# A change to a kernel

A Trainium2 kernel in Tile. Each change is traced through the code before it is run; then its result is given, and at the end why.

## The inputs

From the reference program:

~~~python
D_MODEL = 1024
BATCH = 1
SEQ = 256
DEPTH = 1
GRID_W = 64
CTX_LEN = 256
HEAD_DIM = 64
ATTN_HEADS = 8
ATTN_KV_HEADS = 2
GQA_GROUP = ATTN_HEADS // ATTN_KV_HEADS
RET_HEADS = 8
ATTN_WIDTH = ATTN_HEADS * HEAD_DIM
KV_WIDTH = ATTN_KV_HEADS * HEAD_DIM
RET_WIDTH = RET_HEADS * HEAD_DIM
MIX_WIDTH = ATTN_WIDTH + RET_WIDTH
IN_PROJ_WIDTH = ATTN_WIDTH + 2 * KV_WIDTH + 4 * RET_WIDTH
SPLITS = (ATTN_WIDTH, ATTN_WIDTH + KV_WIDTH, ATTN_WIDTH + 2 * KV_WIDTH,
          ATTN_WIDTH + 2 * KV_WIDTH + RET_WIDTH, ATTN_WIDTH + 2 * KV_WIDTH + 2 * RET_WIDTH,
          ATTN_WIDTH + 2 * KV_WIDTH + 3 * RET_WIDTH)
FFN_HIDDEN = -(-8 * D_MODEL // (3 * 256)) * 256
N_MOD = 6
QBLOCK = 128
RET_CHUNK = 128
ROPE_BASE = 10000.0
ATTN_SCALE = HEAD_DIM ** -0.5
EPS = 1e-6
D_MIX = D_MODEL
HGRN_W = D_MIX // 2
CONV_W = D_MIX - HGRN_W
HGRN_HEADS = 4
HGRN_DV = HGRN_W // HGRN_HEADS
HGRN_DK = 128
HGRN_F = HGRN_HEADS * HGRN_DK
CONV_GROUPS = 8
CONV_K = 3
CHUNK = 64
def setup_inputs(seed=0):
    out = dict(first_inputs(seed))
    for name, value in second_inputs(seed + 1).items():
        if name != "x":
            out[name + "_2"] = value
    return out
def setup_inputs(seed=0):
    import zlib
    import numpy as np
    out = dict(_drawn_inputs(seed))
    spreads = {}
    factors = {'g_post_mix': 2.733,
     'g_post_ffn': 2.841,
     'q_norm_g': 8.0,
     'k_norm_g': 8.0,
     'ffn1_norm_2': 5.902,
     'mix_norm_2': 2.919,
     'lb_param_2': 8.0,
     'hgrn_out_norm_2': 8.0,
     'xattn_norm_2': 8.0,
     'mem_norm_2': 8.0,
     'ffn2_norm_2': 24.046,
     'final_norm_2': 8.085}
    for name, (base, spread) in spreads.items():
        noise = np.random.default_rng([zlib.crc32(name.encode()), seed]).standard_normal(out[name].shape)
        drawn = base * np.exp(spread * noise) if base else spread * noise
        out[name] = __import__('jax').numpy.asarray(drawn.astype(out[name].dtype))
    for name, factor in factors.items():
        out[name] = (out[name] * factor).astype(out[name].dtype)
    return out
~~~

## The kernel

This version passes the check below. Parts that the changes do not touch are left out, as marked.

~~~python
from contextlib import ExitStack
import numpy as np
import concourse.bass as bass
import concourse.tile as tile
from concourse import mybir
from concourse._compat import with_exitstack
F32 = mybir.dt.float32
F32R = mybir.dt.float32r
U32 = mybir.dt.uint32
I32 = mybir.dt.int32
ACTF = mybir.ActivationFunctionType
ALU = mybir.AluOpType
AXX = mybir.AxisListType.X
P = 128
D = 1024
KT = D // P
FF = 2816
NCH = FF // 256
EPS = 1e-6
RING = 8
RAWS = 4
LOOK = 3
AHEAD = 3
COLS = {}
_n = 0
for _name, _w in (("b_mod", 48), ("g_pre_mix", 8), ("g_pre_ffn", 8), ("ffn1_norm_2", 8), ("mix_norm_2", 8),
                  ("xattn_norm_2", 8), ("mem_norm_2", 8), ("ffn2_norm_2", 8), ("c", 8), ("c_ctx", 8),
                  ("lb_param_2", 8), ("conv_w_2", 12)):
    COLS[_name] = _n
    _n += _w
NCOL = _n
ROWS = {}
_n = 0
# ... lines 34 to 38 left out
NROW = _n
K_ID = 0
K_COS = 128
K_SIN = K_COS + 128
K_POS = K_SIN + 128
NKEEP = K_POS + 8
NDIFF = 4 * P
NMASK = 7 * 128
NCONST = NKEEP + NDIFF + NMASK
# ... lines 48 to 73 left out
class Costed:
    def __init__(self, pe):
        self.pe = pe
        self.spent = 0.0
    def matmul(self, out, lhsT, rhs, start, stop):
        n = 1
        for d in rhs.shape[1:]:
            n *= d
        self.spent += n / 2400.0 * (1 if rhs.dtype == F32R else 4) + 0.003
        self.pe.matmul(out=out, lhsT=lhsT, rhs=rhs, start=start, stop=stop)
    def transpose(self, out, in_, ident):
        self.spent += 0.11
        self.pe.transpose(out, in_, ident)
@with_exitstack
def blocks_kernel(ctx: ExitStack, tc: tile.TileContext, a, out):
# ... lines 89 to 93 left out
    const = ctx.enter_context(tc.tile_pool(name="const", bufs=1))
    wp = ctx.enter_context(tc.tile_pool(name="wp", bufs=1))
    sp = ctx.enter_context(tc.tile_pool(name="sp", bufs=1))
    ps = ctx.enter_context(tc.tile_pool(name="ps", bufs=1, space=bass.MemoryType.PSUM))
    serial = [0]
    def nm(base):
        serial[0] += 1
        return f"{base}{serial[0]}"
    def k4(shape=(P, D), dt=F32):
        return sp.tile(list(shape), dt, tag="k4", bufs=7, name=nm("k4_"))
    def kr(shape=(P, D), dt=F32):
        return sp.tile(list(shape), dt, tag="row", bufs=2, name=nm("row_"))
    def km(shape=(P, D), dt=F32):
        return sp.tile(list(shape), dt, tag="macc", bufs=2, name=nm("macc_"))
    def k2(shape=(P, 512), dt=F32):
        return sp.tile(list(shape), dt, tag="k2", bufs=12, name=nm("k2_"))
    def k1(shape=(P, 256), dt=F32):
        return sp.tile(list(shape), dt, tag="k1", bufs=4, name=nm("k1_"))
    def kh(shape=(P, 2, P), dt=F32R):
        return sp.tile(list(shape), dt, tag="kh", bufs=6, name=nm("kh_"))
    def sm(n):
        return sp.tile([P, n], F32, tag="sm", bufs=32, name=nm("sm_"), padded_shape=[P, 16])
    def pmm(shape=(P, 512)):
        return ps.tile(list(shape), F32, tag="mm", bufs=2, name=nm("mm_"))
    def ptp(shape=(P, 4, P)):
        return ps.tile(list(shape), F32, tag="tp", bufs=2, name=nm("tp_"))
    def pacc(shape=(P, 512)):
        return ps.tile(list(shape), F32, tag="acc", bufs=4, name=nm("acc_"))
    keep = const.tile([P, NKEEP], F32, name="keep")
    cols = const.tile([P, NCOL], F32, name="cols")
    small = const.tile([P, 144], F32, name="small")
    ident = keep[:, K_ID:K_ID + P]
    x_res = {t: const.tile([P, D], F32, name=f"x_{t}") for t in "AB"}
    ktm = const.tile([P, 8, 256], F32, name="ktm")
    vm = const.tile([P, 2, D], F32, name="vm")
    ones = const.tile([P, P], F32, name="ones")
    def col(name, j):
        o = COLS[name] + j
        return cols[:, o:o + 1]
    def row_src(name):
        o, w = ROWS[name]
        return a["rows"][o:o + w].partition_broadcast(P)
    order = []
    at = {"dma": 0, "use": 0, "cur": -1, "raw": 0, "live": 0, "look": LOOK}
    class Unit:
        def __init__(self, shape, parts, uses, kind="split"):
            self.shape, self.parts, self.uses, self.kind = shape, parts, uses, kind
            self.ok = False
            self.index = len(order)
            order.append(self)
        def load(self):
            if self.parts is None:
                return
            raw = wp.tile([P, 1024], F32, tag="raw", bufs=RAWS, name=nm("raw_"))
            self.raw = raw.rearrange("p (a b) -> p a b", a=self.shape[0])
            for c0, c1, src in self.parts:
                nc.sync.dma_start(out=self.raw[:, :, c0:c1], in_=src)
        def prepare(self):
            if self.kind == "split":
                hi = wp.tile([P, 1024], F32R, tag="hi", bufs=RING, name=nm("hi_"))
                lo = wp.tile([P, 1024], F32R, tag="lo", bufs=RING, name=nm("lo_"))
                self.hi, self.lo = (z.rearrange("p (a b) -> p a b", a=self.shape[0]) for z in (hi, lo))
                act(out=self.hi, in_=self.raw, func=ACTF.Copy)
                dve.tensor_tensor(out=self.lo, in0=self.raw, in1=self.hi, op=ALU.subtract)
            elif self.kind != "plain":
                self.kind(self)
            self.ok = True
        def get(self):
            assert self.ok
            at["cur"] = max(at["cur"], self.index)
            self.uses -= 1
            if self.uses == 0:
                if self.kind == "split":
                    at["live"] -= 1
                else:
                    at["raw"] -= 1
            return (self.hi, self.lo) if self.kind == "split" else self.raw
    def prefetch():
        while True:
            moved = False
            if at["dma"] < len(order) and (order[at["dma"]].parts is None or at["raw"] < RAWS):
                u = order[at["dma"]]
                u.load()
                at["raw"] += u.parts is not None
                at["dma"] += 1
                moved = True
            if at["use"] < at["dma"] and at["use"] <= at["cur"] + at["look"]:
                u = order[at["use"]]
                if u.kind != "split" or at["live"] < RING:
                    u.prepare()
                    if u.kind == "split":
                        at["live"] += 1
                    if u.kind != "plain" and u.parts is not None:
                        at["raw"] -= 1
                    if u.kind not in ("plain", "split"):
                        at["cur"] = max(at["cur"], u.index) if at["cur"] == u.index - 1 else at["cur"]
                        skipped.add(u.index)
                    at["use"] += 1
                    moved = True
            while at["cur"] + 1 in skipped:
                at["cur"] += 1
            if not moved:
                return
    skipped = set()
    def w_unit(w, r0, kt, c0, width, uses, kind="split"):
        src = w[r0:r0 + kt * P, c0:c0 + width].rearrange("(k p) c -> p k c", p=P)
        return Unit((kt, width), [(0, width, src)], uses, kind)
    clock = [0.0]
    def drive(*gens):
        threads = [[g, 0.0, None] for g in gens]
        idle = 0
        while threads:
            prefetch()
            can = [th for th in threads if th[1] <= clock[0] + 1e-6 and (th[2] is None or th[2].ok)]
            strict = [th for th in can if th[2] is None or th[2].index <= at["cur"]
                      or at["use"] > min(th[2].index + AHEAD, len(order) - 1)]
            can = strict or can
            if can:
                th = can[0]
            else:
                later = [th[1] for th in threads if th[2] is None or th[2].ok]
                assert later, "every thread waits for a unit"
                clock[0] = max(clock[0], min(later))
                continue
            before = pe.spent
            try:
                delay, need = next(th[0])
            except StopIteration:
                threads.remove(th)
                continue
            finally:
                clock[0] += pe.spent - before
            idle = 0 if pe.spent > before else idle + 1
            at["look"] = LOOK + idle // 12
            assert idle < 20000, ("no thread goes on", at, [(th[0].__name__, th[0].gi_frame.f_lineno,
                                  th[2] and (th[2].index, th[2].ok)) for th in threads])
            th[1], th[2] = clock[0] + delay, need
    def until(cond):
        while not cond():
            yield 0.2, None
    def mm3(o, lh, ll, rh, rl, start, stop):
        pe.matmul(out=o, lhsT=lh, rhs=rh, start=start, stop=False)
        pe.matmul(out=o, lhsT=lh, rhs=rl, start=False, stop=False)
        pe.matmul(out=o, lhsT=ll, rhs=rh, start=False, stop=stop)
    def rstd_of(ss, width, n=1):
        v, u, q = sm(n), sm(n), sm(n)
        dve.tensor_scalar(out=v, in0=ss, scalar1=1.0 / width, scalar2=EPS, op0=ALU.mult, op1=ALU.add)
        dve.tensor_scalar(out=u.bitcast(I32), in0=v.bitcast(I32), scalar1=-0.5, scalar2=float(0x5F3759DF),
                          op0=ALU.mult, op1=ALU.add)
        for beta in (3.0, 12.0, 768.0):
            if n == 1:
                dve.scalar_tensor_tensor(out=q, in0=u, scalar=u, in1=v, op0=ALU.mult, op1=ALU.mult)
            else:
                dve.tensor_tensor(out=q, in0=u, in1=u, op=ALU.mult)
                dve.tensor_tensor(out=q, in0=q, in1=v, op=ALU.mult)
            dve.scalar_tensor_tensor(out=u, in0=q, scalar=beta, in1=u, op0=ALU.subtract, op1=ALU.mult)
        dve.tensor_scalar(out=u, in0=u, scalar1=-1.0 / 8192, scalar2=None, op0=ALU.mult)
        return u
    def square_sum(x):
        junk = k4()
        ss = sm(1)
        act(out=junk, in_=x, func=ACTF.Square, accum_out=ss)
        return ss
    def rms(x):
        return rstd_of(square_sum(x), D)
    def t_bank(src, b, m=4):
        t = ptp()
        for j in range(m):
            pe.transpose(t[:, j, :], src[:, (b + j) * P:(b + j + 1) * P], ident)
        return t
    def split_cols(hi, lo, gname, t, b):
        for j in range(4):
            act(out=hi[:, b + j, :], in_=t[:, j, :], func=ACTF.Copy, scale=col(gname, b + j))
        for j in range(4):
            dve.scalar_tensor_tensor(out=lo[:, b + j, :], in0=t[:, j, :], scalar=col(gname, b + j),
                                     in1=hi[:, b + j, :], op0=ALU.mult, op1=ALU.subtract)
    def split_plain(hi, lo, t, b, m=4):
        act(out=hi[:, b:b + m, :], in_=t[:, 0:m, :], func=ACTF.Copy)
        dve.tensor_tensor(out=lo[:, b:b + m, :], in0=t[:, 0:m, :], in1=hi[:, b:b + m, :], op=ALU.subtract)
    def xt_pair():
        return k4((P, 8, P), F32R), k4((P, 8, P), F32R)
    def xj_pair(dt=F32R):
        return tuple(sp.tile([P, 8, 256], dt, tag=f"xj{i}", bufs=1, name=nm(f"xj{i}_")) for i in range(2))
    def bc3(v, n, w):
        return v.unsqueeze(2).to_broadcast([P, n, w])
    def flat(v):
        return v.rearrange("p a b -> p (a b)")
    w_mod, w_in, w_out, wkv = a["w_mod"][0], a["w_in"][0], a["w_out"][0], a["w_kv_mem_2"][0]
    w_in2 = a["w_in_2"][0]
    accs = {}
    done = set()
    x_in = {}
    def mod_unit(j, kt):
        def consume(u):
            for c in ((0, 1) if j < 2 else (0,)):
                s = csil[:, 8 * c + kt:8 * c + kt + 1]
                if kt == 0:
                    accs[j, c] = km()
                    dve.tensor_scalar(out=accs[j, c], in0=u.raw[:, 0, :], scalar1=s, scalar2=None, op0=ALU.mult)
                else:
                    dve.scalar_tensor_tensor(out=accs[j, c], in0=u.raw[:, 0, :], scalar=s, in1=accs[j, c],
                                             op0=ALU.mult, op1=ALU.add)
            if kt == 7:
                done.add(("sum", j))
        Unit((1, D), [(0, D, w_mod[kt * P:(kt + 1) * P, j * D:(j + 1) * D])], 1, consume)
    def load_x(t):
        def consume(u):
            i = "ABCD".index(t)
            src = a["x"] if t in "AB" else a["ctx"]
            x_in[t] = x_res[t] if t in "AB" else k4()
            nc.sync.dma_start(out=x_in[t], in_=src[0, (i % 2) * P:(i % 2 + 1) * P, :])
        Unit(None, None, 1, consume)
    mods = [(j, kt) for j in range(6) for kt in range(8)]
    def some_mod(n=1):
        for _ in range(n):
            if mods:
                mod_unit(*mods.pop(0))
    u_vm, u_km = [], []
    for kt in range(8):
        u_vm.append(w_unit(wkv, kt * P, 1, D, D, 1, "plain"))
        some_mod()
    for j in range(8):
        u_km.append(w_unit(wkv, 0, 8, j * P, P, 1))
        some_mod()
        if j % 2 == 1:
            load_x("CDAB"[j // 2])
    def group(c0, uses):
        g = []
        for i in range(4):
            g.append(w_unit(w_in, 256 * i, 2, c0, 512, uses))
            some_mod()
        return g
    u_kv = [w_unit(w_in, 512 * i, 4, 512, 256, 4) for i in range(2)]
    u_qa, u_kr, u_vr, u_qr, u_gr = group(0, 2), group(1280, 4), group(1792, 4), group(768, 2), group(2304, 2)
    def units8(w, rows=range(8), mod=False):
        g = []
        for i in rows:
            g.append(w_unit(w, P * i, 1, 0, D, 2))
            if mod and len(mods) > 8:
                some_mod()
        return g
    def ffn_units(parts_in, w_down):
        gu, dn = [], [None] * NCH
        def down(c):
            dn[c] = [w_unit(w_down, 256 * c + P * k, 1, 0, D, 2) for k in range(2)]
        for c in range(NCH):
            quad = []
            for i in range(4):
                r = slice(256 * i, 256 * (i + 1))
                parts = []
                for q, (w, off) in enumerate(parts_in):
                    src = w[r, off + 256 * c:off + 256 * (c + 1)].rearrange("(k p) c -> p k c", p=P)
                    parts.append((256 * q, 256 * (q + 1), src))
                quad.append(Unit((2, 512), parts, 2))
            gu.append(quad)
            some_mod()
            if c > 0:
                down(c - 1)
        down(NCH - 1)
        return gu, dn
    def units2(c0):
        return [[w_unit(w_in2, 0, 8, c0 + 256 * i + P * b, P, 1) for b in range(2)] for i in range(2)]
    u_out = units8(w_out, mod=True)
    f0 = ffn_units([(a["w_ffn_in"][0], 0), (a["w_ffn_in"][0], FF)], a["w_ffn_out"][0])
    f1 = ffn_units([(a["ffn1_gate_2"][0], 0), (a["ffn1_up_2"][0], 0)], a["ffn1_down_2"][0])
    u_zi = [w_unit(w_in2, 256 * i, 2, 1024, 512, 2) for i in range(4)]
    u_zg = [w_unit(w_in2, 256 * i, 2, 1536, 512, 2) for i in range(4)]
    u_zf, u_zq, u_zc, u_zu, u_zb = units2(512), units2(0), units2(2560), units2(3072), units2(2048)
    u_out2 = units8(a["w_out_2"][0], (4, 5, 6, 7, 0, 1, 2, 3))
# ... lines 363 to 365 left out
    nc.scalar.dma_start(out=cols, in_=a["cols"])
    mem_t = [k4() for _ in range(2)]
    for i in range(2):
        nc.sync.dma_start(out=mem_t[i], in_=a["mem_2"][0, i * P:(i + 1) * P, :])
    nc.scalar.dma_start(out=keep, in_=a["consts"][:, 0:NKEEP])
    o0 = ROWS["q_norm_g"][0]
    nc.scalar.dma_start(out=small, in_=a["rows"][o0:o0 + 144].partition_broadcast(P))
    pool.memset(ones, 1.0)
    csil = const.tile([P, 16], F32, name="csil")
    act(out=csil, in_=cols[:, COLS["c"]:COLS["c"] + 16], func=ACTF.Silu)
    modc = const.tile([P, 6, 2, 8], F32, name="modc")
    xt, xsT = {}, {}
    mh, ml = xj_pair()
    m32, mem_ss = [], sm(2)
    for i in range(2):
        m = k4((P, 8, P))
        m32.append(m)
        for b in (0, 4):
            t = t_bank(mem_t[i], b)
            for j in range(4):
                g = col("mem_norm_2", b + j)
                if j < 2:
                    act(out=m[:, b + j, :], in_=t[:, j, :], func=ACTF.Copy, scale=g)
                else:
                    dve.tensor_scalar(out=m[:, b + j, :], in0=t[:, j, :], scalar1=g, scalar2=None, op0=ALU.mult)
    for i in range(2):
        act(out=k4(), in_=mem_t[i], func=ACTF.Square, accum_out=mem_ss[:, i:i + 1])
        c = slice(i * P, (i + 1) * P)
        act(out=mh[:, :, c], in_=m32[i], func=ACTF.Copy)
        dve.tensor_tensor(out=ml[:, :, c], in0=m32[i], in1=mh[:, :, c], op=ALU.subtract)
    mem_r = rstd_of(mem_ss, D, 2)
    def memory():
        acc = [[pacc() for _ in range(2)] for _ in range(2)]
        for kt in range(8):
            yield 0, u_vm[kt]
            w = u_vm[kt].get()
            for i in range(2):
                for h in range(2):
                    s = slice(h * 512, (h + 1) * 512)
                    pe.matmul(out=acc[i][h], lhsT=m32[i][:, kt, :], rhs=w[:, 0, s], start=(kt == 0), stop=(kt == 7))
        rows = k1((P, 2, P))
        for i in range(2):
            for h in range(2):
                act(out=vm[:, i, h * 512:(h + 1) * 512], in_=acc[i][h], func=ACTF.Copy, scale=mem_r[:, i:i + 1])
            pool.tensor_scalar(out=rows[:, i, :], in0=ident, scalar1=mem_r[:, i:i + 1], scalar2=None, op0=ALU.mult)
        yield 0, u_km[0]
        t = ptp((P, 256))
        pe.matmul(out=t, lhsT=ones, rhs=flat(rows), start=True, stop=True)
        rbc = k1()
        act(out=rbc, in_=t, func=ACTF.Copy)
        for j in range(8):
            yield 0, u_km[j]
            hi, lo = u_km[j].get()
            if j % 2 == 0:
                t = pmm((P, 2, 256))
            for k in range(8):
                mm3(t[:, j % 2, :], hi[:, k, :], lo[:, k, :], mh[:, k, :], ml[:, k, :], k == 0, k == 7)
            if j % 2 == 1:
                dve.tensor_tensor(out=ktm[:, j - 1:j + 1, :], in0=t, in1=rbc.unsqueeze(1).to_broadcast([P, 2, 256]),
                                  op=ALU.mult)
        done.add("memory")
    def inputs():
        for t in "CDAB":
            yield from until(lambda: t in x_in)
            ss = square_sum(x_in[t])
            yield 0, None
            r = rstd_of(ss, D)
            xs = k4()
            act(out=xs, in_=x_in[t], func=ACTF.Copy, scale=r)
            yield 4, None
            y = k4((P, 8, P))
            for b in (0, 4):
                tb = t_bank(xs, b)
                act(out=y[:, b:b + 4, :], in_=tb, func=ACTF.Copy)
                yield 0.5, None
            xsT[t] = y
    def mod_cols(j):
        for c in ((0, 1) if j < 2 else (0,)):
            acc = accs.pop((j, c))
            t = ptp((P, 8))
            for k in range(8):
                pe.matmul(out=t[:, k:k + 1], lhsT=acc[:, k * P:(k + 1) * P], rhs=ones[:, 0:1], start=True, stop=True)
            b = cols[:, COLS["b_mod"] + 8 * j:COLS["b_mod"] + 8 * j + 8]
            dve.tensor_tensor(out=modc[:, j, c, :], in0=t, in1=b, op=ALU.add)
    def mod_scale(j, gname):
        for c in ((0, 1) if j < 2 else (0,)):
            g = cols[:, COLS[gname]:COLS[gname] + 8]
            dve.scalar_tensor_tensor(out=modc[:, j, c, :], in0=modc[:, j, c, :], scalar=1.0, in1=g,
                                     op0=ALU.add, op1=ALU.mult)
    gtg = {}
    def mod_row(j, name, bname, gname):
        acc = accs.pop((j, 0))
        b = km()
        nc.scalar.dma_start(out=b, in_=row_src(bname))
        g = kr()
        nc.scalar.dma_start(out=g, in_=row_src(gname))
        yield 2.5, None
        for h in range(2):
            s = slice(h * 512, (h + 1) * 512)
            t = ptp((P, 512))
            pe.matmul(out=t, lhsT=ones, rhs=acc[:, s], start=True, stop=True)
            dve.tensor_tensor(out=b[:, s], in0=t, in1=b[:, s], op=ALU.add)
            dve.tensor_tensor(out=g[:, s], in0=g[:, s], in1=b[:, s], op=ALU.mult)
            yield 0, None
        gtg[name] = g
    def modulation():
        for j in range(6):
            yield from until(lambda: ("sum", j) in done)
            if j == 2:
                yield from mod_row(2, "m", "b_gt_m", "g_post_mix")
# ... lines 476 to 483 left out
    mod_thread = modulation()
    def modulated(hi, lo, src, j, c, b):
        y = k2((P, 4, P))
        for i in range(4):
            s1, s2 = modc[:, j + 1, c, b + i:b + i + 1], modc[:, j, c, b + i:b + i + 1]
            dve.tensor_scalar(out=y[:, i, :], in0=src[:, i, :], scalar1=s1, scalar2=s2, op0=ALU.mult, op1=ALU.add)
        act(out=hi[:, b:b + 4, :], in_=y, func=ACTF.Copy)
        dve.tensor_tensor(out=lo[:, b:b + 4, :], in0=y, in1=hi[:, b:b + 4, :], op=ALU.subtract)
    lg = const.tile([P, 16], F32, name="lg")
    dec = const.tile([P, 8, 8], F32, name="dec")
    rope = const.tile([P, 3, 2, 2, 64], F32, name="rope")
    lb = const.tile([P, 3, 4], F32, name="lb")
    def small_tables():
# ... lines 497 to 525 left out
        dve.tensor_scalar(out=lb[:, 1, :], in0=lb[:, 0, :], scalar1=-1.0, scalar2=1.0, op0=ALU.mult, op1=ALU.add)
    def tables(kind, i):
        if kind == "r":
            return keep[:, K_COS + 64 * i:K_COS + 64 * i + 64], keep[:, K_SIN + 64 * i:K_SIN + 64 * i + 64]
        return rope[:, kind, i, 0, :], rope[:, kind, i, 1, :]
    def do_rope(dst, src, n, kind, i):
        t1, t2 = tables(kind, i)
        tmp = k2((P, n, 64))
        def bc(t, w):
            return t.unsqueeze(1).to_broadcast([P, n, w])
        dve.tensor_tensor(out=dst, in0=src, in1=bc(t1, 64), op=ALU.mult)
        dve.tensor_tensor(out=tmp[:, :, 0:32], in0=src[:, :, 32:64], in1=bc(t2[:, 0:32], 32), op=ALU.mult)
        dve.tensor_tensor(out=tmp[:, :, 32:64], in0=src[:, :, 0:32], in1=bc(t2[:, 32:64], 32), op=ALU.mult)
        dve.tensor_tensor(out=dst, in0=dst, in1=tmp, op=ALU.add)
    def head_squares(ss, src, n, width):
        sq = k2((P, n, width))
        act(out=sq, in_=src, func=ACTF.Square)
        dve.tensor_reduce(out=ss, in_=sq, axis=AXX, op=ALU.add)
    st = {}
    def proj(t, units, width, delay=0):
        o = pacc((P, width))
        kt = 0
        for u in units:
            yield delay, u
            delay = 0
            hi, lo = u.get()
            for k in range(u.shape[0]):
                mm3(o, xt[t][0][:, kt, :], xt[t][1][:, kt, :], hi[:, k, :], lo[:, k, :], kt == 0, kt == 7)
                kt += 1
        st["o"] = o
    def v3(o):
        return o.rearrange("p (n d) -> p n d", d=64)
    key_tile = {"C": 0, "D": 1, "A": 2, "B": 3}
    qT, vr, gr, kfb, att_o, att_l, attT, retT = {}, {}, {}, {}, {}, {}, {}, {}
    def projections():
# ... lines 561 to 622 left out
        for i, t in enumerate("CDAB"):
# ... lines 624 to 626 left out
            if t in "CD":
                tb = t_bank(flat(kk["AB"[i]]), 0)
                act(out=krT[:, :, i * P:(i + 1) * P], in_=tb, func=ACTF.Copy)
        qq = {}
        for i, t in enumerate("AB"):
            yield from proj(t, u_qr, 512)
            qq[t] = k2((P, 8, 64))
            do_rope(qq[t], v3(st["o"]), 8, "r", i)
        o = pacc((P, 8, 64))
        for h in range(8):
            for i, t in enumerate("CD"):
                pe.matmul(out=o[:, h, :], lhsT=flat(kfb[t][:, h]), rhs=vr[t][:, h, :], start=(i == 0), stop=(i == 1))
        st["state"] = state = k2((P, 8, 64))
        act(out=state, in_=o, func=ACTF.Copy)
        st["qq"] = qq
        done.add("qr")
        for i, t in enumerate("AB"):
            yield from proj(t, u_gr, 512)
            gr[t] = k2((P, 8, 64))
            act(out=flat(gr[t]), in_=st["o"], func=ACTF.Silu)
        done.add("gr")
    def attention(t):
        yield from until(lambda: "q" in done)
        kT, va = st["kT"], st["va"]
        att_o[t] = pacc((P, 8, 64))
        att_l[t] = sm(8)
        for h in range(8):
            g, j = divmod(h, 4)
            s = pmm()
            sl = slice(64 * g, 64 * g + 64)
            pe.matmul(out=s, lhsT=qT[t][sl, j, :], rhs=flat(kT[sl]), start=True, stop=True)
            m = sm(1)
            dve.tensor_reduce(out=m, in_=s, axis=AXX, op=ALU.max)
            dve.tensor_scalar(out=m, in0=m, scalar1=-0.125, scalar2=None, op0=ALU.mult)
            p = k2()
            act(out=p, in_=s, func=ACTF.Exp, scale=0.125, bias=m, accum_out=att_l[t][:, h:h + 1])
            yield 2.4, None
            tb = t_bank(p, 0)
            pT = k2((P, 4, P))
            act(out=pT, in_=tb, func=ACTF.Copy)
            yield 1.0, None
            for i in range(4):
                pe.matmul(out=att_o[t][:, h, :], lhsT=pT[:, i, :], rhs=va[:, i, 64 * g:64 * g + 64],
                          start=(i == 0), stop=(i == 3))
        r = sm(8)
        dve.reciprocal(out=r, in_=att_l[t])
        y = k2((P, 8, 64))
        dve.tensor_tensor(out=y, in0=att_o[t], in1=bc3(r, 8, 64), op=ALU.mult)
        yield 1.5, None
        attT[t] = (k2((P, 4, P), F32R), k2((P, 4, P), F32R))
        split_plain(*attT[t], t_bank(flat(y), 0), 0)
        done.add(("att", t))
    def retention():
        yield from until(lambda: "qr" in done)
        qq, state, krT = st["qq"], st["state"], st["krT"]
        dist = k2((P, 4, P))
        nc.scalar.dma_start(out=dist, in_=a["consts"][:, NKEEP:NKEEP + NDIFF].rearrange("p (a b) -> p a b", a=4))
        j0, j1 = xj_pair(F32)
        qrT = j1[:, 0:4, :]
        qf = j1[:, 4:8, :].rearrange("p a (e b d) -> p (a e) b d", b=2, d=64)
        qfT = {}
        for i, t in enumerate("AB"):
            yield 1, None
            act(out=qrT[:, :, i * P:(i + 1) * P], in_=t_bank(flat(qq[t]), 0), func=ACTF.Copy)
            for b in range(2):
                dve.tensor_tensor(out=qf[:, :, b, :], in0=qq[t], in1=bc3(dec[:, 2 * b + i, :], 8, 64), op=ALU.mult)
            yield 1.5, None
            qfT[t] = j0[:, 4 * i:4 * i + 4, :].rearrange("p a (b c) -> p (a b) c", b=2)
            for b in (0, 4):
                act(out=qfT[t][:, b:b + 4, :], in_=t_bank(qf.rearrange("p n b d -> p (n b d)"), b), func=ACTF.Copy)
                yield 0.5, None
        yield from until(lambda: ("att", "A") in done and ("att", "B") in done and "gr" in done)
        ret_o = {t: pacc((P, 8, 64)) for t in "AB"}
        def decays(h):
            e1, e2, off = k1((P, P)), k1((P, P)), k1((P, 2, P))
            f, b = lg[:, h:h + 1], lg[:, 8 + h:9 + h]
            act(out=e1, in_=dist[:, 0, :], func=ACTF.Exp, scale=f)
            act(out=e2, in_=dist[:, 1, :], func=ACTF.Exp, scale=b)
            act(out=off[:, 0, :], in_=dist[:, 2, :], func=ACTF.Exp, scale=f)
            act(out=off[:, 1, :], in_=dist[:, 3, :], func=ACTF.Exp, scale=b)
            dve.tensor_tensor(out=e1, in0=e1, in1=e2, op=ALU.mult)
            dve.tensor_tensor(out=e1, in0=e1, in1=ident, op=ALU.add)
            return e1, off
# ... lines 710 to 723 left out
        for h in range(8):
# ... lines 725 to 728 left out
            wh = w.pop(h)
            for i, t in enumerate("AB"):
                o = ret_o[t][:, h, :]
                pe.matmul(out=o, lhsT=qfT[t][:, h, :], rhs=state[:, h, :], start=True, stop=False)
                for k, u in enumerate("AB"):
                    pe.matmul(out=o, lhsT=wh[:, 2 * k + i, :], rhs=vr[u][:, h, :], start=False, stop=(k == 1))
        mu, ss, y = sm(16), sm(16), {}
        for i, t in enumerate("AB"):
            m = mu[:, 8 * i:8 * i + 8]
            dve.tensor_reduce(out=m, in_=ret_o[t], axis=AXX, op=ALU.add)
            dve.tensor_scalar(out=m, in0=m, scalar1=1.0 / 64, scalar2=None, op0=ALU.mult)
            y[t] = k2((P, 8, 64))
            dve.tensor_tensor(out=y[t], in0=ret_o[t], in1=bc3(m, 8, 64), op=ALU.subtract)
            head_squares(ss[:, 8 * i:8 * i + 8], y[t], 8, 64)
            dve.tensor_tensor(out=y[t], in0=y[t], in1=gr[t], op=ALU.mult)
        done.add("ret_o")
        r = rstd_of(ss, 64, 16)
        for i, t in enumerate("AB"):
            dve.tensor_tensor(out=y[t], in0=y[t], in1=bc3(r[:, 8 * i:8 * i + 8], 8, 64), op=ALU.mult)
        yield 6, None
        for t in "AB":
            hl = (k2((P, 4, P), F32R), k2((P, 4, P), F32R))
            split_plain(*hl, t_bank(flat(y[t]), 0), 0)
            retT[t] = hl
            yield 0, None
    def lin8(units, parts, acc, delay=0, wait=None):
        for kt, u in enumerate(units):
            if kt == 4 and wait:
                yield from until(wait)
                delay = 1.0
            yield delay, u
            delay = 0
            hi, lo = u.get()
            lh, ll = parts(kt)
            for h in range(2):
                s = slice(h * 512, (h + 1) * 512)
                mm3(acc[h], lh, ll, hi[:, 0, s], lo[:, 0, s], kt == 0, kt == 7)
    def post(t, acc, gate):
        ss = sm(2)
        for h in range(2):
            act(out=k2(), in_=acc[h], func=ACTF.Square, accum_out=ss[:, h:h + 1])
        s1 = sm(1)
        dve.tensor_tensor(out=s1, in0=ss[:, 0:1], in1=ss[:, 1:2], op=ALU.add)
        r = rstd_of(s1, D)
        for h in range(2):
            s = slice(h * 512, (h + 1) * 512)
            tmp = k2()
            dve.scalar_tensor_tensor(out=tmp, in0=acc[h], scalar=r, in1=gate[:, s], op0=ALU.mult, op1=ALU.mult)
            dve.tensor_tensor(out=x_res[t][:, s], in0=x_res[t][:, s], in1=tmp, op=ALU.add)
    def add_res(t, acc, scale=None):
        for h in range(2):
            s = slice(h * 512, (h + 1) * 512)
            if scale is None:
                dve.tensor_tensor(out=x_res[t][:, s], in0=x_res[t][:, s], in1=acc[h], op=ALU.add)
            else:
                dve.scalar_tensor_tensor(out=x_res[t][:, s], in0=acc[h], scalar=scale, in1=x_res[t][:, s],
                                         op0=ALU.mult, op1=ALU.add)
    def ffn(xh, xl, units, rstd, acc, delay):
        gu, dn = units
        hvs, hts = {}, {}
        def turn(c):
            hv = hvs.pop(c)
            hts[c] = (kh(), kh())
            split_plain(*hts[c], t_bank(hv, 0, 2), 0, 2)
        def down(c, delay=0):
            for k in range(2):
                yield delay, dn[c][k]
                delay = 0
                hi, lo = dn[c][k].get()
                hh, hl = hts[c]
                for h in range(2):
                    s = slice(h * 512, (h + 1) * 512)
                    mm3(acc[h], hh[:, k, :], hl[:, k, :], hi[:, 0, s], lo[:, 0, s],
                        c == 0 and k == 0, c == NCH - 1 and k == 1)
            hts.pop(c)
        for c in range(NCH):
            for i in range(4):
                yield delay, gu[c][i]
                delay = 0
                if i == 0:
                    o = pmm()
                hi, lo = gu[c][i].get()
                for k in range(2):
                    kt = 2 * i + k
                    mm3(o, xh[:, kt, :], xl[:, kt, :], hi[:, k, :], lo[:, k, :], kt == 0, kt == 7)
                if i == 0 and c > 0:
                    turn(c - 1)
            sl, hv = k1(), k1()
            act(out=sl, in_=o[:, 0:256], func=ACTF.Silu, scale=rstd)
            dve.scalar_tensor_tensor(out=hv, in0=o[:, 256:512], scalar=rstd, in1=sl, op0=ALU.mult, op1=ALU.mult)
            hvs[c] = hv
            if c > 0:
                yield from down(c - 1)
        yield 0.2, None
        turn(NCH - 1)
        yield from down(NCH - 1, 1.2)
    def norm_t(t, gname):
        xh, xl = xt_pair()
        yield 0.7, None
        split_cols(xh, xl, gname, t_bank(x_res[t], 0), 0)
        yield 0.2, None
        split_cols(xh, xl, gname, t_bank(x_res[t], 4), 4)
        st[t] = xh, xl, rms(x_res[t])
    def scaled(t):
        r = rms(x_res[t])
        xs = k4()
        for h in range(2):
            s = slice(h * 512, (h + 1) * 512)
            act(out=xs[:, s], in_=x_res[t][:, s], func=ACTF.Copy, scale=r)
        return xs
    def pacc2():
        return [pacc() for _ in range(2)]
# ... lines 841 to 847 left out
        xs = scaled(t)
# ... lines 849 to 864 left out
        xs = scaled(t)
# ... lines 866 to 877 left out
        for u, kind in ((u_zi, 0), (u_zg, 1)):
# ... lines 879 to 889 left out
    def joint(us):
        o = pacc((P, 2, 256))
        for b, u in enumerate(us):
            for half in range(2):
                yield 0, u
                if half == 0:
                    hi, lo = u.get()
                for k in range(4 * half, 4 * half + 4):
                    mm3(o[:, b, :], hi[:, k, :], lo[:, k, :], hj["h"][:, k, :], hj["l"][:, k, :], k == 0, k == 7)
        st["o"] = o
# ... lines 900 to 995 left out
    def seg2(t):
# ... lines 997 to 999 left out
        acc = pacc2()
        def parts(k):
            if k < 4:
                return tuple(z[:, k, c] for z in st["yc"])
            return tuple(z[:, k - 4, :] for z in yhT[t])
# ... lines 1005 to 1075 left out
_BIG = ["x", "ctx", "w_mod", "w_in", "w_out", "w_ffn_in", "w_ffn_out", "mem_2", "ffn1_gate_2", "ffn1_up_2",
# ... lines 1077 to 1087 left out
    rows = np.zeros((NROW,), np.float32)
# ... lines 1089 to 1097 left out
def kernel(**inputs):
# ... lines 1099 to 1105 left out
    for name, v in data.items():
        arrays[f"in_{name}_dram"] = v
        args[name] = nc.dram_tensor(f"in_{name}_dram", v.shape, mybir.dt.from_np(v.dtype), kind="ExternalInput").ap()
    out = nc.dram_tensor("out_0_dram", (1, 256, D), F32, kind="ExternalOutput").ap()
# ... lines 1110 to 1114 left out
MANUAL = True
~~~

## The check

Each version is built for the chip and then run in the instruction-level simulator with its race detector on. The run must end, and the outputs must be finite and agree with the reference within bounds. A version can fail by a data race, a semaphore race, a deadlock, NaN or inf, wrong values, a read of memory that it has not written, or a refusal by the build. The simulator fills memory that was never written with NaN and refuses most reads of bytes that still belong to an earlier tile. Tile gives a tile its slot at its first write; tiles of one tag take their slots in the order in which the code first writes them, while other ready work may be reordered; a deadlock over slots is found when the kernel is built. The race detector takes semaphore waits and drains, with what follows from them, as order. Queue order serves between TensorE's matmuls and transposes, except in the row-tile case below; on another engine it does not order a compute instruction's write after an earlier compute instruction's read, whatever the distance. It also counts as data races, when nothing orders them, two engines on one PSUM bank and 32-partition quadrant, reads included; two matmuls from different row tiles of one tiling mode into one bank and quadrant; and two Pool instructions in which different Q7 cores both read or both write the same 16 partitions, the cores being counted from each operand's start partition. A wait on an engine's compute instruction covers its earlier compute instructions. Most reads of SBUF or PSUM bytes last written under another tensor's name are refused, padding included.

## Change 1, to the kernel above

~~~diff
--- before.py
+++ after.py
@@ -19,8 +19,9 @@
 EPS = 1e-6
 RING = 8
 RAWS = 4
-LOOK = 3
+LOOK = 6
 AHEAD = 3
+PACE = 1.1
 COLS = {}
 _n = 0
 for _name, _w in (("b_mod", 48), ("g_pre_mix", 8), ("g_pre_ffn", 8), ("ffn1_norm_2", 8), ("mix_norm_2", 8),
@@ -134,16 +135,16 @@
         o, w = ROWS[name]
         return a["rows"][o:o + w].partition_broadcast(P)
     order = []
-    at = {"dma": 0, "use": 0, "cur": -1, "raw": 0, "live": 0, "look": LOOK}
+    at = {"dma": 0, "use": 0, "cur": -1, "raw": 0, "live": 0, "look": LOOK, "next": 0.0}
+    clock = [0.0]
     class Unit:
-        def __init__(self, shape, parts, uses, kind="split"):
+        def __init__(self, shape, parts, uses, kind="split", cost=0.0):
             self.shape, self.parts, self.uses, self.kind = shape, parts, uses, kind
             self.ok = False
+            self.cost = PACE if kind == "split" else 0.0 if kind == "plain" or not parts else cost
             self.index = len(order)
             order.append(self)
         def load(self):
-            if self.parts is None:
-                return
             raw = wp.tile([P, 1024], F32, tag="raw", bufs=RAWS, name=nm("raw_"))
             self.raw = raw.rearrange("p (a b) -> p a b", a=self.shape[0])
             for c0, c1, src in self.parts:
@@ -171,19 +172,20 @@
     def prefetch():
         while True:
             moved = False
-            if at["dma"] < len(order) and (order[at["dma"]].parts is None or at["raw"] < RAWS):
+            if at["dma"] < len(order) and (not order[at["dma"]].parts or at["raw"] < RAWS):
                 u = order[at["dma"]]
                 u.load()
-                at["raw"] += u.parts is not None
+                at["raw"] += bool(u.parts)
                 at["dma"] += 1
                 moved = True
-            if at["use"] < at["dma"] and at["use"] <= at["cur"] + at["look"]:
+            if at["use"] < at["dma"] and at["use"] <= at["cur"] + at["look"] and clock[0] >= at["next"]:
                 u = order[at["use"]]
                 if u.kind != "split" or at["live"] < RING:
                     u.prepare()
+                    at["next"] = max(at["next"], clock[0] - 1) + u.cost
                     if u.kind == "split":
                         at["live"] += 1
-                    if u.kind != "plain" and u.parts is not None:
+                    if u.kind != "plain" and u.parts:
                         at["raw"] -= 1
                     if u.kind not in ("plain", "split"):
                         at["cur"] = max(at["cur"], u.index) if at["cur"] == u.index - 1 else at["cur"]
@@ -198,26 +200,25 @@
     def w_unit(w, r0, kt, c0, width, uses, kind="split"):
         src = w[r0:r0 + kt * P, c0:c0 + width].rearrange("(k p) c -> p k c", p=P)
         return Unit((kt, width), [(0, width, src)], uses, kind)
-    clock = [0.0]
     def drive(*gens):
-        threads = [[g, 0.0, None] for g in gens]
+        threads = [[g, 0.0, None, False] for g in gens]
         idle = 0
         while threads:
             prefetch()
             can = [th for th in threads if th[1] <= clock[0] + 1e-6 and (th[2] is None or th[2].ok)]
-            strict = [th for th in can if th[2] is None or th[2].index <= at["cur"]
+            strict = [th for th in can if th[2] is None or th[2].index <= at["cur"] or th[3]
                       or at["use"] > min(th[2].index + AHEAD, len(order) - 1)]
             can = strict or can
             if can:
                 th = can[0]
             else:
                 later = [th[1] for th in threads if th[2] is None or th[2].ok]
-                assert later, "every thread waits for a unit"
-                clock[0] = max(clock[0], min(later))
+                clock[0] = max(clock[0], min(min(later, default=1e9), clock[0] + 0.2))
+                idle += 1
                 continue
             before = pe.spent
             try:
-                delay, need = next(th[0])
+                delay, need, *urgent = next(th[0])
             except StopIteration:
                 threads.remove(th)
                 continue
@@ -227,7 +228,7 @@
             at["look"] = LOOK + idle // 12
             assert idle < 20000, ("no thread goes on", at, [(th[0].__name__, th[0].gi_frame.f_lineno,
                                   th[2] and (th[2].index, th[2].ok)) for th in threads])
-            th[1], th[2] = clock[0] + delay, need
+            th[1], th[2], th[3] = clock[0] + delay, need, bool(urgent)
     def until(cond):
         while not cond():
             yield 0.2, None
@@ -295,14 +296,17 @@
                                              op0=ALU.mult, op1=ALU.add)
             if kt == 7:
                 done.add(("sum", j))
-        Unit((1, D), [(0, D, w_mod[kt * P:(kt + 1) * P, j * D:(j + 1) * D])], 1, consume)
+        Unit((1, D), [(0, D, w_mod[kt * P:(kt + 1) * P, j * D:(j + 1) * D])], 1, consume, 2.2 if j < 2 else PACE)
     def load_x(t):
         def consume(u):
-            i = "ABCD".index(t)
-            src = a["x"] if t in "AB" else a["ctx"]
+            done.add(("x", t))
+        i = "ABCD".index(t)
+        src = a["x"] if t in "AB" else a["ctx"]
+        u = Unit(None, [], 1, consume)
+        def load():
             x_in[t] = x_res[t] if t in "AB" else k4()
             nc.sync.dma_start(out=x_in[t], in_=src[0, (i % 2) * P:(i % 2 + 1) * P, :])
-        Unit(None, None, 1, consume)
+        u.load = load
     mods = [(j, kt) for j in range(6) for kt in range(8)]
     def some_mod(n=1):
         for _ in range(n):
@@ -312,11 +316,11 @@
     for kt in range(8):
         u_vm.append(w_unit(wkv, kt * P, 1, D, D, 1, "plain"))
         some_mod()
+        if kt in (1, 2, 3, 4):
+            load_x("CDAB"[kt - 1])
     for j in range(8):
-        u_km.append(w_unit(wkv, 0, 8, j * P, P, 1))
-        some_mod()
-        if j % 2 == 1:
-            load_x("CDAB"[j // 2])
+        u_km.append(w_unit(wkv, 0, 8, j * P, P, 1, "plain"))
+        some_mod(2 if j in (1, 2, 3) else 1 if j in (0, 4) else 0)
     def group(c0, uses):
         g = []
         for i in range(4):
@@ -375,7 +379,6 @@
     act(out=csil, in_=cols[:, COLS["c"]:COLS["c"] + 16], func=ACTF.Silu)
     modc = const.tile([P, 6, 2, 8], F32, name="modc")
     xt, xsT = {}, {}
-    mh, ml = xj_pair()
     m32, mem_ss = [], sm(2)
     for i in range(2):
         m = k4((P, 8, P))
@@ -390,10 +393,6 @@
                     dve.tensor_scalar(out=m[:, b + j, :], in0=t[:, j, :], scalar1=g, scalar2=None, op0=ALU.mult)
     for i in range(2):
         act(out=k4(), in_=mem_t[i], func=ACTF.Square, accum_out=mem_ss[:, i:i + 1])
-        c = slice(i * P, (i + 1) * P)
-        act(out=mh[:, :, c], in_=m32[i], func=ACTF.Copy)
-        dve.tensor_tensor(out=ml[:, :, c], in0=m32[i], in1=mh[:, :, c], op=ALU.subtract)
-    mem_r = rstd_of(mem_ss, D, 2)
     def memory():
         acc = [[pacc() for _ in range(2)] for _ in range(2)]
         for kt in range(8):
@@ -403,42 +402,47 @@
                 for h in range(2):
                     s = slice(h * 512, (h + 1) * 512)
                     pe.matmul(out=acc[i][h], lhsT=m32[i][:, kt, :], rhs=w[:, 0, s], start=(kt == 0), stop=(kt == 7))
+            if kt == 5:
+                mem_r = rstd_of(mem_ss, D, 2)
         rows = k1((P, 2, P))
         for i in range(2):
             for h in range(2):
                 act(out=vm[:, i, h * 512:(h + 1) * 512], in_=acc[i][h], func=ACTF.Copy, scale=mem_r[:, i:i + 1])
             pool.tensor_scalar(out=rows[:, i, :], in0=ident, scalar1=mem_r[:, i:i + 1], scalar2=None, op0=ALU.mult)
-        yield 0, u_km[0]
-        t = ptp((P, 256))
-        pe.matmul(out=t, lhsT=ones, rhs=flat(rows), start=True, stop=True)
         rbc = k1()
-        act(out=rbc, in_=t, func=ACTF.Copy)
         for j in range(8):
             yield 0, u_km[j]
-            hi, lo = u_km[j].get()
+            w = u_km[j].get()
+            if j == 1:
+                t = ptp((P, 256))
+                pe.matmul(out=t, lhsT=ones, rhs=flat(rows), start=True, stop=True)
+                act(out=rbc, in_=t, func=ACTF.Copy)
             if j % 2 == 0:
-                t = pmm((P, 2, 256))
-            for k in range(8):
-                mm3(t[:, j % 2, :], hi[:, k, :], lo[:, k, :], mh[:, k, :], ml[:, k, :], k == 0, k == 7)
+                o = pmm((P, 2, 256))
+            for i in range(2):
+                for k in range(8):
+                    pe.matmul(out=o[:, j % 2, i * P:(i + 1) * P], lhsT=w[:, k, :], rhs=m32[i][:, k, :],
+                              start=(k == 0), stop=(k == 7))
             if j % 2 == 1:
-                dve.tensor_tensor(out=ktm[:, j - 1:j + 1, :], in0=t, in1=rbc.unsqueeze(1).to_broadcast([P, 2, 256]),
+                dve.tensor_tensor(out=ktm[:, j - 1:j + 1, :], in0=o, in1=rbc.unsqueeze(1).to_broadcast([P, 2, 256]),
                                   op=ALU.mult)
         done.add("memory")
     def inputs():
-        for t in "CDAB":
-            yield from until(lambda: t in x_in)
-            ss = square_sum(x_in[t])
-            yield 0, None
-            r = rstd_of(ss, D)
+        ss, y = sm(4), {}
+        for i, t in enumerate("CDAB"):
+            yield from until(lambda: ("x", t) in done)
+            y[t] = k4((P, 8, P))
+            act(out=y[t].rearrange("p a b -> p (a b)"), in_=x_in[t], func=ACTF.Square, accum_out=ss[:, i:i + 1])
+        yield 2, None
+        r = rstd_of(ss, D, 4)
+        for i, t in enumerate("CDAB"):
             xs = k4()
-            act(out=xs, in_=x_in[t], func=ACTF.Copy, scale=r)
+            act(out=xs, in_=x_in[t], func=ACTF.Copy, scale=r[:, i:i + 1])
             yield 4, None
-            y = k4((P, 8, P))
             for b in (0, 4):
-                tb = t_bank(xs, b)
-                act(out=y[:, b:b + 4, :], in_=tb, func=ACTF.Copy)
+                act(out=y[t][:, b:b + 4, :], in_=t_bank(xs, b), func=ACTF.Copy)
                 yield 0.5, None
-            xsT[t] = y
+            xsT[t] = y[t]
     def mod_cols(j):
         for c in ((0, 1) if j < 2 else (0,)):
             acc = accs.pop((j, c))
@@ -660,11 +664,11 @@
             dve.tensor_scalar(out=m, in0=m, scalar1=-0.125, scalar2=None, op0=ALU.mult)
             p = k2()
             act(out=p, in_=s, func=ACTF.Exp, scale=0.125, bias=m, accum_out=att_l[t][:, h:h + 1])
-            yield 2.4, None
+            yield 3.2, None
             tb = t_bank(p, 0)
             pT = k2((P, 4, P))
             act(out=pT, in_=tb, func=ACTF.Copy)
-            yield 1.0, None
+            yield 1.8, None
             for i in range(4):
                 pe.matmul(out=att_o[t][:, h, :], lhsT=pT[:, i, :], rhs=va[:, i, 64 * g:64 * g + 64],
                           start=(i == 0), stop=(i == 3))
@@ -756,7 +760,7 @@
             if kt == 4 and wait:
                 yield from until(wait)
                 delay = 1.0
-            yield delay, u
+            yield delay, u, True
             delay = 0
             hi, lo = u.get()
             lh, ll = parts(kt)
@@ -792,7 +796,10 @@
             split_plain(*hts[c], t_bank(hv, 0, 2), 0, 2)
         def down(c, delay=0):
             for k in range(2):
-                yield delay, dn[c][k]
+                if c < NCH - 2:
+                    yield delay, dn[c][k]
+                else:
+                    yield delay, dn[c][k], True
                 delay = 0
                 hi, lo = dn[c][k].get()
                 hh, hl = hts[c]
~~~

### Trace

Step 1. The diff, hunk by hunk:
- Constants: `LOOK` goes from 3 to 6, and `PACE = 1.1` is new.
- `Unit`: a `cost` is added. `load` no longer tests `parts is None`. `clock` moves up.
- `prefetch`: preparation is paced by `at["next"]`, and the parts tests become truth tests.
- `drive`: an urgent flag is added, and the clock advances by at most 0.2 when nothing can run.
- `mod_unit` gets a cost. `load_x` makes its DMA at load time and its done mark at use time. A k4 tile is taken for C and D only.
- Unit order: the x loads move among `u_vm`, `u_km` becomes plain, and the mods are regrouped.
- `mh, ml` (tags xj0, xj1) and their writers are removed, and `mem_r` moves into `memory`.
- `memory`: keys are computed in plain F32 from `m32`. One ptp tile is now taken at j == 1, and the pmm tiles are renamed `o`.
- `inputs`: four `y` tiles (k4) serve first as Square junk, then one `rstd_of` of width 4 runs, then `xs` (k4) and ptp banks per tile.
- `attention` delays change. `lin8` and the last `down` calls yield urgent.

Step 2. Does `load_x` still work? `u.load = load` shadows the method, so `parts=[]` never reaches the raw allocation. `at["raw"] += bool([])` adds 0, and `prepare` calls `consume`, which only marks done. The closures bind `i` and `src` per call. This closes.

Step 3. Do raw counts hold for plain `u_km`? Each has `uses` 1, so `get` does `at["raw"] -= 1` and `prepare` does not. It returns `self.raw`, of shape [P, 8, 128]. `w[:, k, :]` is [P, 128] in F32, and `m32[i][:, k, :]` is [P, 128] in F32, so the operand types agree. The output `o[:, j % 2, i*P:(i+1)*P]` lies within one 2 KiB bank. Four groups share it on disjoint columns and run one after another, so a later start clears bits only after an earlier group has finished. Legal.

Step 4. Is `mem_r` written before use? `if kt == 5:` runs inside the loop, before the vm copies. `mem_ss` is filled by both Squares earlier. `rows` is written by Pool before the `ones` matmul, and `rbc` by `act` at j == 1 before the first multiply, also at j == 1. This closes.

Step 5. Which units come when? The indices are: 0 vm0, 1 mod, 2 vm1, 3 mod, 4 x C, 5 vm2, 6 mod, 7 x D, 8 vm3, 9 mod, 10 x A, 11 vm4, 12 mod, 13 x B, 14 vm5, 15 mod, 16 vm6, 17 mod, 18 vm7, 19 mod, 20 km0, 21 mod, 22 km1. Eight mods follow km0 to km4 (1+2+2+2+1), so accumulator pair j = 1 is complete there.

Step 6. How many k4 slots does `inputs` need? The tag has `bufs=7`. The k4 tiles are mem_t 0 and 1, m32 0 and 1, two Square junks, x C, x D, then y C, y D, y A, y B, then xs C and so on. `x_in` for A and B is `x_res`, which is not k4.

The mem_t tiles and junks end with the set-up Squares and transposes. When y B is to be written, these are live:
- m32 0 and m32 1, read until the km7 matmuls;
- x C and x D, whose last reader is `act(out=xs, in_=x_in[t], ...)`, now after all four y tiles;
- y C, y D and y A, read later as `xsT`.

That is 7 of 7, and y B is the eighth.

Step 7. Which can free a slot for y B? x C is freed only after xs C is written, and xs C is a k4 tile that comes after y B. x D is likewise behind it. y C is rewritten from a bank of xs C before any later use, so it also stands behind y B. Only m32 0 or m32 1 is left, and its last reader is in the km7 trip. In the old text y C came after xs C, with x C freed in turn, so at most 7 were needed.

Step 8. Can km7 be reached without y B? `o` has tag mm with 2 bufs, and `memory` takes one at j = 0, 2, 4 and 6. The one at j = 4 needs the j = 0 tile released by the `ktm` multiply. That multiply reads `rbc`, which reads the ptp tile `t` written at j == 1. `memory` takes no k4, so one question is whether that ptp tile stands behind a blocked one in tag tp.

Step 9. Trace of the clock, assuming `memory()` and `inputs()` are in one `drive` call (the call is not printed, but `inputs` polls marks set by paced preparation). A vm trip is 4 matmuls of 512/2400*4+0.003 = 0.856, so 3.43.
- At 0: units 0 and 1 are prepared, next = 2.2.
- At 3.43: units 2 and 3, next = 2.43+2.2 = 4.63.
- At 6.86: 4 (x C), 5 and 6, so y C is emitted.
- At 10.3: 7 (x D), and y D.
- At 13.7: 10 (x A), and y A.
- At 17.1: 13 (x B), 14 and 15, `use` = 16.

`memory` waits for index 14 and 16 > 17 is false, so it is not strict. `inputs` waits for nothing, so it is strict and goes first. y B is emitted and it sleeps 2.

Step 10. Continued. At 20.6 `use` is 18 and `memory` waits for 16, so it is again not strict. `inputs` emits `rstd_of` and xs C, then sleeps 4 to 24.6. At 24.0 vm7 runs, to 27.4. There `use` is 22 and `memory` waits for km0, index 20 (22 > 23 is false), so `inputs` emits `t_bank(xs, 0)` for C. km0 costs 16*0.216 = 3.46, to about 31.4. There `inputs` emits the second bank, and only then does km1 take `t = ptp((P, 256))`. A different thread order leaves this unchanged, because the strict list puts `inputs` first.

Step 11. The cycle is therefore:
- The j == 1 ptp tile comes after xs C's banks in tag tp.
- Those banks need xs C.
- xs C is after y B in tag k4.
- y B needs an m32 slot.
- That slot needs the km7 matmul.
- km7 needs `o` at j = 4, hence a free mm slot.
- That needs the `ktm` multiply, then `rbc`, then the j == 1 ptp tile.

Reordering of other ready work does not break it, since first writes within a tag keep code order. In the old text xs never needed m32's release.

Step 12. Remaining places. The removal of `mh, ml` takes no wait needed by others, since the xj tags only lose a user. In `inputs`, y rewritten after Square is a same-engine write that Tile tracks. `rstd_of(ss, D, 4)` takes the `n != 1` branch, and `sm(4)` fits the padded 16. Attention delays and urgent flags only change issue order. The effect in `projections`, `seg1` and `scores` is in lines left out.

Step 13. Weighing. No race or value fault was found in the printed lines. The k4 demand of 8 against 7, closed into a cycle by the tp and mm tags, is met while the kernel is built. The doubt is the unprinted `drive` call: if `memory` ran alone first, the cycle would not form. The forecast is a slot deadlock.

Verdict before the run: it deadlocks (chance of passing: 14 in 100).

### Result

The version deadlocked.

~~~text
DeadlockException: Deadlock detected!
Tile k4_40_246 (needed by I-247, InstActivation from kernel.py::435) is waiting for a slot of tag 'k4' of pool 'sp' (bufs=7); all of that tag's slots are held by k4_18_147, k4_26_162, k4_30_179, k4_33_192, k4_37_234, k4_4_89, k4_7_108.
Tile raw_54_319 (needed by I-320, InstDMACopy from kernel.py::151) is waiting for a slot of tag 'raw' of pool 'wp' (bufs=4); all of that tag's slots are held by raw_44_267, raw_45_271, raw_50_294, raw_51_298.
If the tiles on a line above must be live at the same time, raise bufs= for their tag or give some of them another tag.
  line 1117, in kernel: with tile.TileContext(nc) as tc:
~~~

## Trying a fix

Steps 6 to 11 found it. The tile waiting at line 435 is `k4_40_246`, y B. Recounting the serials, `k4_4_89` and `k4_7_108` are the m32 tiles, `k4_18_147` and `k4_26_162` are x C and x D, and `k4_30_179`, `k4_33_192` and `k4_37_234` are y C, y D and y A. The `raw_54_319` wait is likely downstream. One k4 tile must go elsewhere.

~~~diff
--- before.py
+++ after.py
@@ -381,6 +381,7 @@
     xt, xsT = {}, {}
     m32, mem_ss = [], sm(2)
+    mj = xj_pair(F32)
     for i in range(2):
-        m = k4((P, 8, P))
+        m = mj[i][:, :, 0:P]
         m32.append(m)
         for b in (0, 4):
~~~

The two m32 tiles move to tags xj0 and xj1, which the removed `mh` and `ml` held until the km7 matmuls, so later xj users wait as before. Tag k4 then needs x C, x D, four y tiles and xs C, which is 7 of 7, and xs D follows once x C is read. No space is added. The risk is a second slot cycle in macc, tp or k4 through left-out lines of `projections` and the modulation thread. Chance of passing: 76 in 100.

The patched version passed the check.

The pass confirms that freeing two `k4` slots ends the deadlock. The patch cures it and keeps the four-wide `rstd_of` and early y tiles. "One k4 tile must go elsewhere" is one too few. With one m32 tile still in the tag, y B would take the seventh slot, and xs C, which must be written before x C can be released, would find none. With this order of first writes and `bufs=7`, two had to leave the tag. "Likely downstream" fits the pass, which left the raw lines alone. That later xj users wait "as before" rests partly on left-out lines. The pass settles nothing about the chip.

## Why change 1 failed

The rule is that tiles of one tag take their slots in code order, so a tile whose slot can come only from work behind a later tile of its tag never gets one. It comes from the stated check; the message gives the count. Before the change, `y = k4((P, 8, P))` came after `xs` in each trip, so x C could be released before the later y tiles asked for slots.

On a chip. The build stops while the instructions are being ordered, so no program exists and nothing reaches a chip.

The trace in hindsight. The forecast of a slot deadlock was right, with 14 in 100 given to a pass. Steps 6 and 7 decided it, and the message's seven holders and its waiter at line 435 fit their list.

Step 9 assumed the unprinted `drive` call. The serials support its interleaving: `k4_40` comes before `raw_44` and `raw_45`, then `raw_50` and `raw_51`, then `raw_54`. That speaks against step 13's doubt that `memory` might run alone first.

Steps 8 and 11 close the cycle through tags tp and mm. The message lists no wait for a slot of either. It shows a stalled `raw` load, a wait that the trace did not name. Step 13's demand of 8 against 7 is too low: it stops at y B, and xs C, needed before any of the inputs is released, makes it 9. The patched version moves only the m32 tiles and passes, so no second slot fault stood behind this one in the check.

To carry over. When a change moves a tile's first write into an earlier loop so that all copies exist before the loop that releases the inputs, count the live tiles of that tag at the last such write, and add the tiles that the releasing loop must write before its first release. Include tiles held by an interleaved thread, and check that some holder can be released without a later tile of the same tag.
